# Two-layer sequence mixer network with dense and mixture-of-experts feed-forward

A Trainium2 kernel in raw Bass, and a series of changes to it. Each change is traced through the code, then its result is given.

The kernel runs 288 tokens through two layers, each with a mixer of gated convolution, token mixing, short convolution and pooling, followed by a dense feed-forward in the first layer and routed experts in the second. The sync queue streams weight chunks into a ring of six slots; the Scalar and Vector engines split each chunk into high and low parts, and the Tensor engine multiplies both parts into eight PSUM banks. GpSimd loads small parameters and convolution history, forms the sample taps, the pooling sums and the layer-norm roots, and stores the new state. Every engine runs its own program, and counting semaphores such as `z_act`, `z_dve`, `ln_rs`, `mapped_d` and `past_a` order one engine or transfer against another. The expert part loops over work items, at least one for each of the eight experts and up to four extra.

## The inputs

The reference program's inputs, by name, type and shape:

~~~text
x_prompt: float32 [1, 256, 1024]
x_sample: float32 [8, 4, 1024]
state_conv_a: float32 [2, 8, 30, 256]
state_conv_c: float32 [2, 8, 2, 256]
state_pool_d: float32 [2, 8, 15, 256]
ln_in_g: float32 [1024]
ln_in_b: float32 [1024]
w_in: float32 [2, 1024, 2048]
conv_a_w: float32 [2, 31, 256]
conv_a_b: float32 [2, 256]
ln_a_g: float32 [2, 256]
ln_a_b: float32 [2, 256]
ln_v_g: float32 [2, 256]
ln_v_b: float32 [2, 256]
w_s: float32 [2, 4, 128, 128]
b_s: float32 [2, 4, 128]
conv_c_w: float32 [2, 3, 256]
w_pool: float32 [2, 4, 64, 64]
pool_scale: float32 [2, 256]
w_out: float32 [2, 1024, 1024]
ln_mix_g: float32 [2, 1024]
ln_mix_b: float32 [2, 1024]
w_ff_gate: float32 [1, 1024, 3584]
w_ff_up: float32 [1, 1024, 3584]
w_ff_down: float32 [1, 3584, 1024]
w_router: float32 [1, 1024, 8]
w_e_gate: float32 [1, 8, 1024, 3584]
w_e_up: float32 [1, 8, 1024, 3584]
w_e_down: float32 [1, 8, 3584, 1024]
ln_ffn_g: float32 [2, 1024]
ln_ffn_b: float32 [2, 1024]
~~~

## The kernel

This version passes the check below. Parts that the changes do not touch are left out, as marked.

~~~python
from contextlib import ExitStack
import numpy as np
import concourse.bass as bass
from concourse import mybir
ALU = mybir.AluOpType
ACT = mybir.ActivationFunctionType
AX_X = mybir.AxisListType.X
F32 = mybir.dt.float32
F32R = mybir.dt.float32r
I32 = mybir.dt.int32
P = 128
DEPTH, D_MODEL, SEQ, DEC_BATCH, DEC_SEQ = 2, 1024, 256, 8, 4
N_SAMPLE = DEC_BATCH * DEC_SEQ
TOKENS = SEQ + N_SAMPLE
KB = D_MODEL // P
MB = 2
TAPS_A, TAPS_C, POOL_PAST = 31, 3, 15
PAST_A, PAST_C = TAPS_A - 1, TAPS_C - 1
HEADS, CHUNK = 4, 128
D_FF, N_EXPERTS = 3584, 8
FB = D_FF // P
ALPHA = (2.0 * DEPTH) ** 0.25
LN_EPS = 1e-5
TT = 3
TILE_ROWS = [P, P, TOKENS - 2 * P]
SLOTS = 6
SPLIT = 3
FPC = 2
CH = KB * FPC * P
GROUPS = FB // FPC
GC = 512
E_GROUPS = D_FF // GC
GB = GC // P
CPI = 6 * E_GROUPS
assert CPI % SLOTS == 0 and CPI % SPLIT == 0
W = 128
MAX_EXTRA = 2 * TOKENS // (W + 1)
LEVELS = (TOKENS - 1) // W
CAND = LEVELS * N_EXPERTS
N_ITEMS = N_EXPERTS + MAX_EXTRA + 1
LEN_A = PAST_A + SEQ + DEC_BATCH * (PAST_A + DEC_SEQ)
LEN_C = PAST_C + SEQ + DEC_BATCH * (PAST_C + DEC_SEQ)
LEN_D = POOL_PAST + SEQ + DEC_BATCH * (POOL_PAST + DEC_SEQ)
VEC = [("conv_a_w", TAPS_A * MB), ("conv_a_b", MB), ("ln_a_g", MB), ("ln_a_b", MB), ("ln_v_g", MB),
       ("ln_v_b", MB), ("conv_c_w", TAPS_C * MB), ("pool_scale", MB), ("ln_mix_g", KB),
       ("ln_mix_b", KB), ("ln_ffn_g", KB), ("ln_ffn_b", KB)]
VEC_LAYER = sum(n for _, n in VEC)
VEC_ALL = 2 * KB + DEPTH * VEC_LAYER
CST = [("ident", P), ("before", P), ("inv_count", MB * TOKENS), ("slot", W), ("rank8", N_EXPERTS),
       ("valid", TT), ("extra_no", MAX_EXTRA), ("earlier", CAND * CAND), ("cand_expert", CAND),
       ("cand_level", CAND)]
CST_ALL = sum(n for _, n in CST)
Z_BLOCKS = [2, 3, 0, 1, 6, 7, 4, 5, 14, 15, 12, 13, 8, 9, 10, 11]
Z_CHUNKS = [n // FPC for n in Z_BLOCKS[::FPC]]
Z_BY_ACT = [0, 1, 4, 5, 6, 7, 8, 9, 10, 11]
Z_BY_DVE = [2, 3, 12, 13, 14, 15]
LNS = ["in", "v0", "a0", "mix0", "ffn0", "v1", "a1", "mix1", "ffn1"]
LN_BLOCKS = {n: (MB if n[0] in "va" else KB) for n in LNS}
LN_AT = {n: sum(LN_BLOCKS[m] for m in LNS[:i]) for i, n in enumerate(LNS)}
def vec_at(name, layer=None):
    if layer is None:
        return {"ln_in_g": 0, "ln_in_b": KB}[name]
    at = 2 * KB + layer * VEC_LAYER
    for n, size in VEC:
        if n == name:
            return at
        at += size
    raise KeyError(name)
# ... lines 69 to 75 left out
def build(nc, t_in, t_out):
    ctx = ExitStack()
    with ctx:
        def sb(name, shape, dt=F32):
            return ctx.enter_context(nc.sbuf_tensor(name, shape, dt))
        def sem(name):
            return ctx.enter_context(nc.semaphore(name))
# ... lines 83 to 113 left out
        bank = [ctx.enter_context(nc.psum_tensor(f"bank{i}", [P, 512], F32)) for i in range(8)]
# ... lines 115 to 168 left out
        def const(name, dims=None):
            a, n = cst_at(name)
            v = cst[:, a:a + n]
            return v.rearrange("p (a b) -> p a b", a=dims) if dims else v
# ... lines 173 to 209 left out
        def prompt_of(ext, b, past):
            return ext[:, b, past:past + SEQ]
        def samples_of(ext, b, past, lo, hi):
            return ext[:, b, past + SEQ:].rearrange("p (s l) -> p s l", s=DEC_BATCH)[:, :, lo:hi]
        def sample_cols(v):
            return v[:, SEQ:TOKENS].rearrange("p (s l) -> p s l", s=DEC_BATCH)
        def in_chunk(w, c):
            return w[:, c * FPC * P:(c + 1) * FPC * P].rearrange("(k p) n -> p k n", p=P)
        def down_rows(w, c):
            return w[c * FPC * P:(c + 1) * FPC * P, :].rearrange("(k p) n -> p k n", p=P)
# ... lines 220 to 235 left out
        START = len(stream)
        DENSE_AT = len(Z_CHUNKS) + KB // FPC
        DOWN_AT = DENSE_AT + 2 * GROUPS
# ... lines 239 to 245 left out
        def arrived(eng, c):
            eng.wait_ge(ring_in[c % SLOTS], 16 * (c // SLOTS + 1))
        def item_arrived(eng, i, p):
            c = START + p
            eng.wait_ge(ring_in[c % SLOTS], i * (16 * CPI // SLOTS) + 16 * (c // SLOTS + 1))
        def slot_of(c):
            return ring[c % SLOTS][:, :].rearrange("p (k n) -> p k n", n=FPC * P)
        def down_of(c):
            return ring[c % SLOTS][:, :].rearrange("p (k n) -> p k n", n=D_MODEL)
# ... lines 255 to 260 left out
        CUT_AHEAD = 2
        def in_cuts(stage):
            return KB * ["in", "y0", "mix0", "ffn0", "y1"].index(stage)
        Y_ORDER = [6, 7, 4, 5, 2, 3, 0, 1]
        block = ctx.enter_context(nc.Block())
        @block.sync
        def _(sp):
            xt = t_in["x_t"].rearrange("(k p) t -> p k t", p=P)
            for half in range(2):
                sp.dma_start(h[:, 4 * half:4 * half + 4, :], xt[:, 4 * half:4 * half + 4, :]).then_inc(x_in, 16)
            for c, (src, _, _) in enumerate(stream):
                if c >= SLOTS:
                    sp.wait_ge(lo_done, c - SLOTS + 1)
                slot = down_of(c) if src.shape[2] == D_MODEL else slot_of(c)
                sp.dma_start(slot, src).then_inc(ring_in[c % SLOTS], 16)
            names = {"gate": "w_e_gate", "up": "w_e_up", "down": "w_e_down"}
            def load_item(i, expert):
                for p, (kind, g, half) in enumerate(item_chunks):
                    c = START + p
                    sp.wait_ge(lo_done, i * CPI + (c - SLOTS + 1))
                    w = t_in[names[kind]][0]
                    if kind == "down":
                        rows = GC // 2
                        at = g * GC + half * rows
                        src = w[bass.ds(expert, 1), at:at + rows, :]
                        slot = down_of(c)
                    else:
                        rows = D_MODEL // 2
                        src = w[bass.ds(expert, 1), half * rows:(half + 1) * rows, g * GC:(g + 1) * GC]
                        slot = ring[c % SLOTS][:, :].rearrange("p (k n) -> p k n", n=GC)
                    src = src.rearrange("e (k p) n -> p (e k) n", p=P)
                    sp.dma_start(slot, src).then_inc(ring_in[c % SLOTS], 16)
            with sp.Fori(0, N_EXPERTS) as i:
                load_item(i, i)
            sp.wait_ge(table_ready, 1)
            n_items = sp.value_load(table[0:1, 0:1], min_val=N_EXPERTS, max_val=N_EXPERTS + MAX_EXTRA)
            with sp.If(n_items > N_EXPERTS):
                with sp.Fori(N_EXPERTS, n_items) as i:
                    expert = sp.value_load(table[0:1, bass.ds(i - (N_EXPERTS - 1), 1)],
                                           min_val=0, max_val=N_EXPERTS - 1)
                    load_item(i, expert)
            y_out = t_out["y_t"].rearrange("(k p) t -> p k t", p=P)
            for half in range(2):
                sp.wait_ge(ln_out, LN_AT["ffn1"] + 4 * (half + 1))
                sp.dma_start(y_out[:, 4 * half:4 * half + 4, :], h[:, 4 * half:4 * half + 4, :]).then_inc(st_y, 16)
            sp.wait_ge(st_y, 32)
        @block.tensor
        def _(pe):
            mm = nc.tensor.matmul
            def ln_sums(name, x, sq, weights, ready):
                n, nb = LNS.index(name), LN_BLOCKS[name]
                for b in range(nb):
                    ready(b)
                    last = mm(bank[6][:, 0:TOKENS], weights[:, :], x[:, b, :], start=(b == 0), stop=(b == nb - 1))
                last.then_inc(ln_mean, 1)
                yield
                for b in range(nb):
                    pe.wait_ge(ln_sq, LN_AT[name] + b + 1)
                    last = mm(bank[7][:, 0:TOKENS], weights[:, :], sq[:, b, :], start=(b == 0), stop=(b == nb - 1))
                last.then_inc(ln_var, 1)
                yield
                pe.wait_ge(ln_rs, n + 1)
                for t in range(TT):
                    rows = TILE_ROWS[t]
                    last = mm(bank[7][:, t * P:t * P + rows], rstd_tok[0:rows, t:t + 1].broadcast_to([rows, P]),
                              ident[0:rows, 0:rows], start=True, stop=True)
                last.then_inc(ln_spread, 1)
                yield
            def large_ln(name, ready):
                for _ in ln_sums(name, r if name != "in" else h, sq_l, ones_model, ready):
                    pass
# ... lines 332 to 336 left out
            def z_block(layer, n, c0):
                if n % FPC == 0:
                    pe.wait_ge(lo_done, c0 + n // FPC + 1)
                if n >= 6:
                    if n - 6 in Z_BY_ACT:
                        pe.wait_ge(z_act, len(Z_BY_ACT) * layer + Z_BY_ACT.index(n - 6) + 1)
                    else:
                        pe.wait_ge(z_dve, len(Z_BY_DVE) * layer + Z_BY_DVE.index(n - 6) + 1)
                at = Z_BLOCKS[n] % FPC * P
                for k in range(KB):
                    if n == 0:
                        pe.wait_ge(in_lo_done, in_cuts("ffn0" if layer else "in") + k + 1)
                    last = w_parts(bank[n % 6][:, 0:TOKENS], c0 + n // FPC, k * FPC * P + at, x_hi[:, k, :],
                                   x_lo[:, k, :], k == 0, k == KB - 1)
                last.then_inc(z_ready, 1)
            def mixer(layer, c0):
                name_v, name_a = f"v{layer}", f"a{layer}"
                ln_v = ln_sums(name_v, gv, sq_s, ones_mix,
                               lambda b: pe.wait_ge(z_act, 10 * layer + 3 + b))
                ln_a = ln_sums(name_a, acc_a, sq_s, ones_mix,
                               lambda b: (pe.wait_ge(conv_a, MB * TAPS_A * (layer + 1)),
                                          pe.wait_ge(summed_s, 2 * MB * (layer + 1))))
                for n in range(8):
                    z_block(layer, n, c0)
                next(ln_v)
                for n in range(8, 11):
                    z_block(layer, n, c0)
                next(ln_v)
                for n in range(11, 13):
                    z_block(layer, n, c0)
                next(ln_v)
                for n in range(13, 16):
                    z_block(layer, n, c0)
                for b in range(MB):
                    pe.wait_ge(pool_step, 8 * (layer + 1))
                    pe.wait_ge(z_act, 10 * (layer + 1))
                    mm(bank[4 + b][:, 0:TOKENS], w_pool[:, layer, b, :], dd[:, b, :],
                       start=True, stop=True).then_inc(mapped_d, 1)
                pe.wait_ge(ln_out, LN_AT[name_v] + MB)
                for t in range(2):
                    for b in range(MB):
                        last = nc.tensor.transpose(bank[6][:, t * 256 + b * P:t * 256 + (b + 1) * P],
                                                   vn[:, b, t * P:(t + 1) * P], ident)
                last.then_inc(v_turned, 1)
                for b in range(MB):
                    last = nc.tensor.transpose(bank[7][0:N_SAMPLE, b * P:(b + 1) * P], vn[:, b, SEQ:TOKENS], ident)
                last.then_inc(v_turned, 1)
                pe.wait_ge(v_tok_dve, layer + 1)
                pe.wait_ge(v_tok_act, layer + 1)
                pe.wait_ge(z_dve, len(Z_BY_DVE) * layer + 4)
                for b in range(MB):
                    for half in range(2):
                        head, lo = 2 * b + half, 64 * half
                        for t in range(2):
                            mm(bank[b][lo:lo + 64, t * P:(t + 1) * P], v_tok[:, t, head * 64:head * 64 + 64],
                               ws_t[:, layer, head, :], start=True, stop=True)
                        last = mm(bank[b][lo:lo + 64, SEQ:TOKENS], v_tok[0:N_SAMPLE, 2, head * 64:head * 64 + 64],
                                  ws_s[:, layer, head, :], start=True, stop=True)
                    last.then_inc(mixed_b, 1)
                for _ in ln_a:
                    pass
                c1 = c0 + len(Z_CHUNKS)
                for d in range(KB):
                    if d % FPC == 0:
                        pe.wait_ge(lo_done, c1 + d // FPC + 1)
                    for j, k in enumerate(Y_ORDER):
                        if d == 0:
                            pe.wait_ge(in_lo_done, in_cuts(f"y{layer}") + j + 1)
                        if d == 0 and j == 0:
                            pe.wait_ge(ln_xn, LN_AT[name_a] + MB)
                        last = w_parts(bank[(6 + d) % 8][:, 0:TOKENS], c1 + d // FPC, k * FPC * P + d % FPC * P,
                                       x_hi[:, k, :], x_lo[:, k, :], j == 0, j == KB - 1)
                    last.then_inc(proj_ready, 1)
                return c1 + KB // FPC
            def dense(c0):
                for g in range(GROUPS):
                    for which, ready in ((0, gate_ready), (1, up_ready)):
                        c = c0 + 2 * g + which
                        pe.wait_ge(lo_done, c + 1)
                        for f in range(FPC * g, FPC * (g + 1)):
                            if f >= 3 and which == 0:
                                pe.wait_ge(act_done, f - 2)
                            for k in range(KB):
                                if g == 0:
                                    pe.wait_ge(in_lo_done, in_cuts("mix0") + k + 1)
                                last = w_parts(bank[2 * (f % 3) + which][:, 0:TOKENS], c,
                                               k * FPC * P + f % FPC * P, x_hi[:, k, :], x_lo[:, k, :],
                                               k == 0, k == KB - 1)
                            last.then_inc(ready, 1)
                c0 += 2 * GROUPS
                pe.wait_ge(act_done, FB)
                for f in range(FB):
                    c = c0 + f // FPC
                    if f % FPC == 0:
                        pe.wait_ge(lo_done, c + 1)
                    pe.wait_ge(act_lo_done, f + 1)
                    at = f % 2 * TOKENS
                    for d in range(KB):
                        last = w_parts(bank[(6 + d) % 8][:, 0:TOKENS], c, f % FPC * D_MODEL + d * P,
                                       ad_hi[:, at:at + TOKENS], ad_lo[:, at:at + TOKENS], f == 0, f == FB - 1)
                        if f == FB - 1:
                            last.then_inc(proj_ready, 1)
                    if f < FB - 1:
                        last.then_inc(down_chunk, 1)
                return c0 + GROUPS
            pe.wait_ge(ones_ready, 1)
            pe.wait_ge(x_in, 32)
            pe.wait_ge(cst_in, 16)
            large_ln("in", lambda b: None)
            pe.wait_ge(setup, 1)
            pe.wait_ge(par_in, PARAMS * 16)
            pe.wait_ge(cst_in, 16)
            c = mixer(0, 0)
            large_ln("mix0", lambda b: pe.wait_ge(r_ready, b + 1))
            c = dense(c)
            large_ln("ffn0", lambda b: pe.wait_ge(r_ready, KB + b + 1))
            c = mixer(1, c)
            large_ln("mix1", lambda b: pe.wait_ge(r_ready, 2 * KB + b + 1))
# ... lines 455 to 498 left out
            with pe.Fori(0, n_items) as i:
# ... lines 500 to 550 left out
                for d in range(KB):
# ... lines 552 to 557 left out
                    mm(bank[[2, 3, 6, 7][d % 4]][:, 0:TOKENS], y_tok[:, d * P:(d + 1) * P], scat[:, :],
                       start=True, stop=True).then_inc(scattered, 1)
            pe.wait_ge(added, n_items * KB + KB)
            large_ln("ffn1", lambda b: None)
        @block.scalar
        def _(act):
            A = nc.scalar.activation
            def v_at(name, layer, b):
                a = vec_at(name, layer) + b
                return vec[:, a:a + 1]
            def ln_squares(name, x, sq):
                for b in range(LN_BLOCKS[name]):
                    act.wait_ge(ln_xc, LN_AT[name] + b + 1)
                    A(sq[:, b, :], x[:, b, :], ACT.Square).then_inc(ln_sq, 1)
            def ln_gain(name, x, out, g, bias, func=ACT.Identity):
                for b in range(LN_BLOCKS[name]):
                    act.wait_ge(ln_xn, LN_AT[name] + b + 1)
                    A(out[:, b, :], x[:, b, :], func, scale=vec[:, g + b:g + b + 1],
                      bias=vec[:, bias + b:bias + b + 1]).then_inc(ln_out, 1)
            def z_out(layer, n, func, *outs):
                act.wait_ge(z_ready, 16 * layer + n + 1)
# ... lines 579 to 581 left out
                else:
                    A(outs[0], b[:, 0:SEQ], func)
                    last = A(outs[1], sample_cols(b), func)
                last.then_inc(z_act, 1)
            def cut(c):
                if c >= START:
                    item_arrived(act, 0, c - START)
                else:
                    arrived(act, c)
                if c >= SPLIT:
                    act.wait_ge(stream[c - SPLIT][1], stream[c - SPLIT][2])
                A(w_hi[c % SPLIT][:, :], ring[c % SLOTS][:, :], ACT.Copy).then_inc(hi_done, 1)
            def cut_rows(x, ks):
                for k in ks:
                    A(x_hi[:, k, :], x[:, k, :], ACT.Copy).then_inc(in_hi_done, 1)
            def mixer(layer, c0):
                for b in range(MB):
                    z_out(layer, b, ACT.Sigmoid, sig[:, b, :])
                cut(c0 + 3)
                cut(c0 + 4)
                for b in range(MB):
                    z_out(layer, 4 + b, ACT.Gelu, gv[:, b, :])
                cut(c0 + 5)
                for b in range(MB):
                    z_out(layer, 6 + b, ACT.Gelu, gu[:, b, :])
                cut(c0 + 6)
                if layer:
                    act.wait_ge(pool_step, 8)
                    act.wait_ge(st_d, 64)
                for b in range(MB):
                    z_out(layer, 8 + b, ACT.Copy, prompt_of(ext_d, b, POOL_PAST),
                          samples_of(ext_d, b, POOL_PAST, POOL_PAST, POOL_PAST + DEC_SEQ))
                cut(c0 + 7)
                ln_squares(f"v{layer}", gv, sq_s)
                for b in range(MB):
                    z_out(layer, 10 + b, ACT.Copy, cc[:, b, :])
                cut(c0 + 8)
                ln_gain(f"v{layer}", gv, vn, vec_at("ln_v_g", layer), vec_at("ln_v_b", layer))
                cut(c0 + 9)
                cut(c0 + 10)
                act.wait_ge(summed_s, 2 * MB * (layer + 1))
                for b in range(MB):
                    act.wait_ge(mapped_d, 2 * layer + b + 1)
                    A(y[:, 6 + b, :], bank[4 + b][:, 0:TOKENS], ACT.Copy,
                      scale=v_at("pool_scale", layer, b)).then_inc(y_d, 1)
                act.wait_ge(v_turned, 2 * layer + 2)
                A(v_tok[0:N_SAMPLE, 2, :], bank[7][0:N_SAMPLE, 0:MB * P], ACT.Copy).then_inc(v_tok_act, 1)
                act.wait_ge(y_d, 2 * (layer + 1))
                cut_rows(y, [6, 7])
                ln_squares(f"a{layer}", acc_a, sq_s)
                act.wait_ge(z_dve, len(Z_BY_DVE) * (layer + 1))
                cut_rows(y, [4, 5])
                act.wait_ge(y_b, 2 * (layer + 1))
                cut_rows(y, [2, 3])
                ln_gain(f"a{layer}", acc_a, y, vec_at("ln_a_g", layer), vec_at("ln_a_b", layer), ACT.Silu)
                act.wait_ge(ln_out, LN_AT[f"a{layer}"] + MB)
                cut_rows(y, [0, 1])
                for c in range(c0 + 11, c0 + 15):
                    if c < START + CUT_AHEAD:
                        cut(c)
            def large_ln(name, g, bias, cut_after=False):
                x = h if name == "in" else r
                ln_squares(name, x, sq_l)
                if name == "in":
                    cut(0)
                    cut(1)
                for b in range(KB):
                    act.wait_ge(ln_xn, LN_AT[name] + b + 1)
                    A(h[:, b, :], x[:, b, :], ACT.Identity, scale=vec[:, g + b:g + b + 1],
                      bias=vec[:, bias + b:bias + b + 1]).then_inc(ln_out, 1)
                    if cut_after and b:
                        act.wait_ge(ln_out, LN_AT[name] + b)
                        cut_rows(h, [b - 1])
                if cut_after:
                    act.wait_ge(ln_out, LN_AT[name] + KB)
                    cut_rows(h, [KB - 1])
            act.wait_ge(vec_in, 16)
            large_ln("in", vec_at("ln_in_g"), vec_at("ln_in_b"), True)
            cut(2)
# ... lines 661 to 670 left out
            for g in range(GROUPS):
                for f in range(FPC * g, FPC * (g + 1)):
                    act.wait_ge(act_done, f + 1)
                    if f >= 2:
                        act.wait_ge(down_chunk, f - 1)
                    A(ad_hi[:, f % 2 * TOKENS:(f % 2 + 1) * TOKENS], act_d[:, f, :], ACT.Copy).then_inc(act_hi_done, 1)
                if g:
                    cut(DOWN_AT + g + 2)
# ... lines 679 to 683 left out
            for t in range(TT):
                rows = TILE_ROWS[t]
                act.wait_ge(h_turned, 2 * t + 2)
                A(h_tok[0:rows, t, 512:1024], bank[3 + 2 * t][0:rows, :], ACT.Copy).then_inc(h_tok_act, 1)
            act.wait_ge(route, 5)
            A(col[:, 2, :], col[:, 2, :], ACT.Exp).then_inc(exp_done, 1)
            def tokens_hi(n):
                for half in range(2):
                    act.wait_ge(gathered, n * 2 + half + 1)
                    A(x_hi[:, 4 * half:4 * half + 4, 0:W], bank[2 + half][:, :].rearrange("p (k n) -> p k n", k=4),
                      ACT.Copy).then_inc(x_hi_done, 1)
            tokens_hi(0)
            act.wait_ge(table_ready, 1)
            n_items = act.value_load(table[0:1, 0:1], min_val=N_EXPERTS, max_val=N_EXPERTS + MAX_EXTRA)
            with act.Fori(0, n_items) as i:
                for p in range(CPI + 1):
                    for kind, g in before_split(p):
# ... lines 701 to 705 left out
                        if kind == "parts":
                            act.wait_ge(a_turned, i * E_GROUPS + g + 1)
                            A(a_hi, bank[6][:, :].rearrange("p (f n) -> p f n", f=GB),
                              ACT.Copy).then_inc(a_hi_done, 1)
                        if kind == "act" and g == 0:
                            act.wait_ge(sel_turned, i + 1)
                            A(scat[:, :], bank[7][:, 0:TOKENS], ACT.Copy).then_inc(scat_ready, 1)
                    if CUT_AHEAD <= p < CPI:
                        item_arrived(act, i, p)
                        act.wait_ge(chunk_done, i * CPI + p + 1)
                        A(w_hi[(START + p) % SPLIT][:, :], ring[(START + p) % SLOTS][:, :], ACT.Copy).then_inc(hi_done, 1)
                tokens_hi(i + 1)
                with act.If(i < n_items - 1):
                    for p in range(CUT_AHEAD):
                        item_arrived(act, i + 1, p)
                        act.wait_ge(chunk_done, i * CPI + CPI + p + 1)
                        A(w_hi[(START + p) % SPLIT][:, :], ring[(START + p) % SLOTS][:, :], ACT.Copy).then_inc(hi_done, 1)
                act.wait_ge(chunk_done, i * CPI + SPLIT + CPI)
                A(y_tok[:, 512:1024], bank[5][:, :], ACT.Copy).then_inc(yt_act, 1)
            large_ln("ffn1", vec_at("ln_ffn_g", 1), vec_at("ln_ffn_b", 1))
        @block.vector
        def _(dve):
            V = nc.vector
            def v_at(name, layer, b):
                a = vec_at(name, layer) + b
                return vec[:, a:a + 1]
# ... lines 732 to 735 left out
            def cut(c):
                dve.wait_ge(hi_done, c + 1)
                V.tensor_tensor(w_lo[c % SPLIT][:, :], ring[c % SLOTS][:, :], w_hi[c % SPLIT][:, :].bitcast(F32),
                                ALU.subtract).then_inc(lo_done, 1)
# ... lines 740 to 743 left out
            def cut_rows(x, stage, order):
                for j, k in enumerate(order):
                    cut_one(x, stage, j, k)
# ... lines 747 to 755 left out
            def ln_scale(name, x):
                dve.wait_ge(ln_spread, LNS.index(name) + 1)
                for b in range(LN_BLOCKS[name]):
                    V.tensor_tensor(x[:, b, :], x[:, b, :], bank[7][:, 0:TOKENS], ALU.mult).then_inc(ln_xn, 1)
            def residual(use, cuts={}):
                for d in range(KB):
                    dve.wait_ge(proj_ready, KB * use + d + 1)
                    V.scalar_tensor_tensor(out=r[:, d, :], in0=h[:, d, :], scalar=ALPHA,
                                           in1=bank[(6 + d) % 8][:, 0:TOKENS], op0=ALU.mult,
                                           op1=ALU.add).then_inc(r_ready, 1)
                    if d in cuts:
                        cut(cuts[d])
            def mixer(layer, c0):
                dve.wait_ge(past_a, 64 * (layer + 1))
                if layer:
                    dve.wait_ge(st_a, 64)
                for b in range(MB):
                    n = 2 + b
                    dve.wait_ge(z_ready, 16 * layer + n + 1)
                    dve.wait_ge(z_act, 10 * layer + b + 1)
                    V.tensor_tensor(prompt_of(ext_a, b, PAST_A), bank[n % 6][:, 0:SEQ], sig[:, b, 0:SEQ], ALU.mult)
                    V.tensor_tensor(samples_of(ext_a, b, PAST_A, PAST_A, PAST_A + DEC_SEQ),
# ... lines 778 to 781 left out
                def gated():
# ... lines 783 to 785 left out
                    for b in range(MB):
                        n = 12 + b
                        dve.wait_ge(z_ready, 16 * layer + n + 1)
                        dve.wait_ge(z_act, 10 * layer + 9 + b)
                        V.tensor_tensor(prompt_of(ext_c, b, PAST_C), bank[n % 6][:, 0:SEQ], cc[:, b, 0:SEQ], ALU.mult)
                        V.tensor_tensor(samples_of(ext_c, b, PAST_C, PAST_C, PAST_C + DEC_SEQ),
# ... lines 792 to 807 left out
                for tap in range(TAPS_A):
                    if tap in between:
                        between[tap]()
                    for b in range(MB):
# ... lines 812 to 820 left out
                        steps += 1
                dve.wait_ge(v_turned, 2 * layer + 1)
                V.tensor_copy(v_tok[:, 0:2, :], bank[6][:, :].rearrange("p (t n) -> p t n", t=2)).then_inc(v_tok_dve, 1)
                n_out = LEN_C - PAST_C
                for tap in range(TAPS_C):
# ... lines 826 to 838 left out
                    dve.wait_ge(conv_c, 6 * layer + 5 + b)
                    V.tensor_tensor(y[:, 4 + b, 0:SEQ], bank[n % 6][:, 0:SEQ], acc_c[:, b, 0:SEQ], ALU.mult)
                    rows = acc_c[:, b, SEQ + PAST_C:LEN_C].rearrange("p (s l) -> p s l", s=DEC_BATCH)[:, :, 0:DEC_SEQ]
                    V.tensor_tensor(sample_cols(y[:, 4 + b, :]), sample_cols(bank[n % 6]), rows,
                                    ALU.mult).then_inc(z_dve, 1)
                cut_rows(y, f"y{layer}", Y_ORDER[:2])
                for b in range(MB):
                    dve.wait_ge(mixed_b, 2 * layer + b + 1)
                    V.tensor_tensor(cc[:, b, :], bank[b][:, 0:TOKENS], bs[:, layer, b, :], ALU.add).then_inc(b_sum, 1)
                    dve.wait_ge(b_sum, 2 * layer + b + 1)
                    V.tensor_tensor(y[:, 2 + b, :], cc[:, b, :], gu[:, b, :], ALU.mult).then_inc(y_b, 1)
                cut(c0 + 10)
                ln_centre(f"a{layer}", acc_a)
# ... lines 852 to 866 left out
            ln_centre("in", h)
            dve.wait_ge(cst_in, 16)
            cut(0)
            cut(1)
            ln_variance("in")
            ln_scale("in", h)
            cut_rows(h, "in", range(KB))
            cut(2)
            dve.wait_ge(par_in, PARAMS * 16)
            mixer(0, 0)
            n = len(Z_CHUNKS)
            residual(0, {1: n + 3, 3: DENSE_AT, 5: DENSE_AT + 1})
            ln_centre("mix0", r)
            cut(DENSE_AT + 2)
            ln_variance("mix0")
# ... lines 882 to 911 left out
            def step(ins):
                steps[0] += 1
                ins.then_inc(route, 1)
                dve.wait_ge(route, steps[0])
            def over_experts(v):
                return v.unsqueeze(2).broadcast_to([P, TT, N_EXPERTS])
# ... lines 918 to 922 left out
            V.tensor_copy(logit[:, 0:2, :], bank[0][:, 0:16].rearrange("p (t e) -> p t e", t=2))
            V.tensor_copy(logit[0:N_SAMPLE, 2, :], bank[0][0:N_SAMPLE, 16:24]).then_inc(route, 1)
            steps[0] += 1
            dve.wait_ge(route, steps[0])
# ... lines 927 to 1005 left out
            def tokens_lo(n):
                for half in range(2):
                    dve.wait_ge(x_hi_done, n * 2 + half + 1)
                    V.tensor_tensor(x_lo[:, 4 * half:4 * half + 4, 0:W], bank[2 + half][:, :].rearrange("p (k n) -> p k n", k=4),
                                    x_hi[:, 4 * half:4 * half + 4, 0:W].bitcast(F32), ALU.subtract).then_inc(x_lo_done, 1)
            tokens_lo(0)
            n_items = dve.value_load(table[0:1, 0:1], min_val=N_EXPERTS, max_val=N_EXPERTS + MAX_EXTRA)
            with dve.Fori(0, n_items) as i:
# ... lines 1014 to 1019 left out
                for p in range(CPI + 1):
                    for kind, g in before_split(p):
# ... lines 1022 to 1028 left out
                        if kind == "parts":
                            dve.wait_ge(a_hi_done, i * E_GROUPS + g + 1)
                            V.tensor_tensor(a_lo, bank[6][:, :].rearrange("p (f n) -> p f n", f=GB),
                                            a_hi.bitcast(F32), ALU.subtract).then_inc(a_lo_done, 1)
                    if CUT_AHEAD <= p < CPI:
                        dve.wait_ge(hi_done, i * CPI + START + p + 1)
                        V.tensor_tensor(w_lo[(START + p) % SPLIT][:, :], ring[(START + p) % SLOTS][:, :],
                                        w_hi[(START + p) % SPLIT][:, :].bitcast(F32), ALU.subtract).then_inc(lo_done, 1)
                tokens_lo(i + 1)
                with dve.If(i < n_items - 1):
                    for p in range(CUT_AHEAD):
                        dve.wait_ge(hi_done, i * CPI + CPI + START + p + 1)
                        V.tensor_tensor(w_lo[(START + p) % SPLIT][:, :], ring[(START + p) % SLOTS][:, :],
                                        w_hi[(START + p) % SPLIT][:, :].bitcast(F32), ALU.subtract).then_inc(lo_done, 1)
                dve.wait_ge(chunk_done, i * CPI + SPLIT + CPI)
                V.tensor_copy(y_tok[:, 0:512], bank[4][:, :]).then_inc(yt_dve, 1)
                for d in range(KB):
                    dve.wait_ge(scattered, i * KB + d + 1)
                    V.tensor_tensor(r[:, d, :], r[:, d, :], bank[[2, 3, 6, 7][d % 4]][:, 0:TOKENS],
                                    ALU.add).then_inc(added, 1)
            ln_centre("ffn1", r)
            ln_variance("ffn1")
            ln_scale("ffn1", r)
        @block.gpsimd
        def _(pool):
            G = nc.gpsimd
            G.dma_start(vec[:, :], t_in["vec"]).then_inc(vec_in, 16)
            G.dma_start(cst[:, :], t_in["cst"]).then_inc(cst_in, 16)
            G.memset(w_pool[:, :, :, :], 0.0).then_inc(pool_set, 1)
            for layer in range(DEPTH):
                G.dma_start(ws_t[:, layer, :, :], t_in["ws_t"][layer].rearrange("h j i -> j h i")).then_inc(par_in, 16)
                G.dma_start(ws_s[:, layer, :, :], t_in["ws_s"][layer].rearrange("h j i -> j h i")).then_inc(par_in, 16)
                G.dma_start(bs[:, layer, :, :], t_in["bs_t"][layer].rearrange("(k p) t -> p k t", p=P)).then_inc(par_in, 16)
            G.dma_start(w_router[:, :, :], t_in["w_router"][0].rearrange("(k p) e -> p k e", p=P)).then_inc(par_in, 16)
            pool.wait_ge(pool_set, 1)
            for layer in range(DEPTH):
                for half in range(2):
                    lo = 64 * half
                    G.dma_start(w_pool[lo:lo + 64, layer, :, lo:lo + 64],
                                t_in["w_pool"][layer].rearrange("(b two) c d -> two c b d", two=2)[half]).then_inc(par_in, 16)
            def load_past(layer):
                for ext, past, src, done in ((ext_a, PAST_A, "past_a", past_a), (ext_c, PAST_C, "past_c", past_c),
# ... lines 1071 to 1077 left out
            load_past(0)
            pool.wait_ge(par_in, PARAMS * 16)
            for layer in range(DEPTH):
                G.affine_select(out=ws_t[:, layer, :, :], in_=ws_t[:, layer, :, :], compare_op=ALU.is_ge, fill=0.0,
                                base=0, pattern=[[0, HEADS], [1, CHUNK]], channel_multiplier=-1)
            w4 = ws_s[:, :, :, :].rearrange("p l h i -> p (l h) i")
            G.affine_select(out=w4, in_=w4, compare_op=ALU.is_ge, fill=0.0, base=0,
                            pattern=[[0, DEPTH * HEADS], [1, N_SAMPLE]], channel_multiplier=-1).then_inc(pool_set, 1)
            pool.wait_ge(pool_set, 2)
            w5 = ws_s[:, :, :, :].rearrange("p l h (s i) -> p (l h) s i", s=DEC_BATCH)
            G.affine_select(out=w5, in_=w5, compare_op=ALU.is_ge, fill=0.0, base=0,
                            pattern=[[0, DEPTH * HEADS], [-DEC_SEQ, DEC_BATCH], [0, DEC_SEQ]],
                            channel_multiplier=1).then_inc(setup, 1)
            def layer_norm_root(name):
                n = LNS.index(name)
                pool.wait_ge(ln_ve, n + 1)
                G.tensor_tensor(rstd_tok[:, :], var_tok[:, :], minus_half[:, :], ALU.pow).then_inc(ln_rs, 1)
            def pooling(layer):
                base = 8 * layer
                pool.wait_ge(past_d, 64 * (layer + 1))
                pool.wait_ge(z_act, 10 * layer + 8)
                n = LEN_D
                def add(dst, src, p0, b0, shift, lo):
                    return G.tensor_tensor(dst[p0:P, b0:MB, lo:n], src[p0:P, b0:MB, lo:n],
                                           src[p0:P, b0:MB, lo - shift:n - shift], ALU.add)
                add(sum_a, ext_d, 0, 0, 1, 1).then_inc(pool_step, 1)
                pool.wait_ge(pool_step, base + 1)
                add(sum_b, sum_a, 0, 0, 2, 3).then_inc(pool_step, 1)
                pool.wait_ge(pool_step, base + 2)
                add(sum_a, sum_b, 0, 1, 4, 7).then_inc(pool_step, 1)
                pool.wait_ge(pool_step, base + 3)
                add(sum_b, sum_a, 64, 1, 8, 15).then_inc(pool_step, 1)
                pool.wait_ge(pool_step, base + 4)
                inv = const("inv_count", MB)
                for lo, s in ((0, sum_a), (64, sum_b)):
                    hi = lo + 64
                    G.tensor_tensor(dd[lo:hi, :, 0:SEQ], s[lo:hi, :, POOL_PAST:POOL_PAST + SEQ],
                                    inv[lo:hi, :, 0:SEQ], ALU.mult)
                    for b in range(MB):
                        last = G.tensor_tensor(sample_cols(dd[:, b, :])[lo:hi],
                                               samples_of(s, b, POOL_PAST, POOL_PAST, POOL_PAST + DEC_SEQ)[lo:hi],
                                               sample_cols(inv[:, b, :])[lo:hi], ALU.mult)
                    last.then_inc(pool_step, 1)
                pool.wait_ge(pool_step, base + 6)
                G.tensor_tensor(dd[:, :, 0:SEQ], dd[:, :, 0:SEQ], ext_d[:, :, POOL_PAST:POOL_PAST + SEQ],
                                ALU.subtract).then_inc(pool_step, 1)
                for b in range(MB):
                    last = G.tensor_tensor(sample_cols(dd[:, b, :]), sample_cols(dd[:, b, :]),
                                           samples_of(ext_d, b, POOL_PAST, POOL_PAST, POOL_PAST + DEC_SEQ), ALU.subtract)
                last.then_inc(pool_step, 1)
            def store_rows(layer, ext, past, name, done):
                for b in range(MB):
                    G.dma_start(t_out[name + "_p"][layer, b * P:(b + 1) * P], ext[:, b, SEQ:SEQ + past]).then_inc(done, 16)
                    G.dma_start(t_out[name + "_s"][layer, b * P:(b + 1) * P],
                                samples_of(ext, b, past, DEC_SEQ, DEC_SEQ + past)).then_inc(done, 16)
            layer_norm_root("in")
            pool.wait_ge(cst_in, 16)
            pool.wait_ge(ones_ready, 2)
            for layer in range(DEPTH):
                pool.wait_ge(z_dve, 6 * layer + 2)
                at = vec_at("conv_a_w", layer)
                for b in range(MB):
                    taps = vec[:, at + b:at + b + MB * (TAPS_A - 1) + 1:MB]
                    for l in range(DEC_SEQ):
                        last = G.tensor_tensor(prod_s[b][:, :, l, :], samples_of(ext_a, b, PAST_A, l, l + TAPS_A),
                                               taps.unsqueeze(1).broadcast_to([P, DEC_BATCH, TAPS_A]), ALU.mult)
                    last.then_inc(prods, 1)
                pooling(layer)
                store_rows(layer, ext_a, PAST_A, "conv_a", st_a)
                store_rows(layer, ext_d, POOL_PAST, "pool_d", st_d)
                layer_norm_root(f"v{layer}")
                layer_norm_root(f"a{layer}")
                pool.wait_ge(z_dve, 6 * layer + 4)
                store_rows(layer, ext_c, PAST_C, "conv_c", st_c)
                pool.wait_ge(ln_out, LN_AT[f"v{layer}"] + MB)
                for b in range(MB):
                    G.dma_start(t_out["v_p"][layer, b * P:(b + 1) * P], vn[:, b, SEQ - CHUNK:SEQ]).then_inc(st_v, 16)
                    G.dma_start(t_out["v_s"][layer, b * P:(b + 1) * P], vn[:, b, SEQ:TOKENS]).then_inc(st_v, 16)
                if layer + 1 < DEPTH:
                    pool.wait_ge(z_dve, 6 * layer + 6)
                    for s in (st_a, st_c, st_d):
                        pool.wait_ge(s, 64 * (layer + 1))
                    load_past(layer + 1)
                layer_norm_root(f"mix{layer}")
                layer_norm_root(f"ffn{layer}")
            for s in (st_a, st_c, st_d, st_v):
                pool.wait_ge(s, 64 * DEPTH)
PARAMS = 3 * DEPTH + 1 + 2 * DEPTH
_OUTS = {"y_t": (D_MODEL, TOKENS), "conv_a_p": (DEPTH, MB * P, PAST_A), "conv_a_s": (DEPTH, MB * P, DEC_BATCH, PAST_A),
# ... lines 1167 to 1169 left out
def constants():
# ... lines 1171 to 1176 left out
    c["slot"] = np.tile(np.arange(W), (P, 1))
    c["rank8"] = np.tile(N_EXPERTS - np.arange(N_EXPERTS), (P, 1))
    c["valid"] = np.stack([np.arange(P) < n for n in TILE_ROWS], 1)
    c["extra_no"] = np.tile(np.arange(MAX_EXTRA), (P, 1))
    c["earlier"] = np.tile(np.tril(np.ones((CAND, CAND)), -1).reshape(-1), (P, 1))
    c["cand_expert"] = np.tile(np.arange(CAND) % N_EXPERTS, (P, 1))
    c["cand_level"] = np.tile(np.arange(CAND) // N_EXPERTS, (P, 1))
    return np.concatenate([c[n].reshape(P, size) for n, size in CST], axis=1).astype(np.float32)
def kernel(**inputs):
# ... lines 1186 to 1198 left out
    arrays["ws_s"] = np.tile(x["w_s"][:, :, :DEC_SEQ, :DEC_SEQ].transpose(0, 1, 3, 2), (1, 1, DEC_BATCH, DEC_BATCH))
    bias = np.concatenate([x["b_s"], x["b_s"], np.tile(x["b_s"][:, :, :DEC_SEQ], (1, 1, DEC_BATCH))], axis=2)
# ... lines 1201 to 1205 left out
    t_in = {k[3:]: nc.dram_tensor(k, v.shape, F32, kind="ExternalInput").ap() for k, v in arrays.items()}
    t_out = {k: nc.dram_tensor(f"out_{k}", s, F32, kind="ExternalOutput").ap() for k, s in _OUTS.items()}
# ... lines 1208 to 1212 left out
    def prompt_rows(name):
        return got[f"out_{name}_p"].transpose(0, 2, 1)[:, None]
    def sample_rows(name):
        return got[f"out_{name}_s"].transpose(0, 2, 3, 1)
# ... lines 1217 to 1221 left out
~~~

## The check

Each version is built for the chip and then run in the instruction-level simulator with its race detector on. The run must end, and the outputs must be finite and agree with the reference within bounds. A version can fail by a data race (a PSUM bank conflict among them), a semaphore race, a deadlock, NaN or inf, wrong values, a read of memory that it has not written, or a refusal by the build. The simulator fills memory that was never written with NaN and refuses most reads of bytes that still belong to an earlier tile.

## Change 1, to the kernel above

~~~diff
--- before.py
+++ after.py
@@ -842,6 +842,7 @@
                     V.tensor_tensor(sample_cols(y[:, 4 + b, :]), sample_cols(bank[n % 6]), rows,
                                     ALU.mult).then_inc(z_dve, 1)
                 cut_rows(y, f"y{layer}", Y_ORDER[:2])
+                dve.wait_ge(par_in, PARAMS * 16)
                 for b in range(MB):
                     dve.wait_ge(mixed_b, 2 * layer + b + 1)
                     V.tensor_tensor(cc[:, b, :], bank[b][:, 0:TOKENS], bs[:, layer, b, :], ALU.add).then_inc(b_sum, 1)
@@ -872,7 +873,7 @@
             ln_scale("in", h)
             cut_rows(h, "in", range(KB))
             cut(2)
-            dve.wait_ge(par_in, PARAMS * 16)
+            dve.wait_ge(vec_in, 16)
             mixer(0, 0)
             n = len(Z_CHUNKS)
             residual(0, {1: n + 3, 3: DENSE_AT, 5: DENSE_AT + 1})
~~~

The change moves the Vector engine's wait on par_in from before mixer(0, 0) to just before bs is read, and puts a wait on vec_in in its old place. Two things are to be checked: whether every loaded parameter that the Vector engine reads before the new par_in wait is covered by vec_in or another wait, and whether each read of bs follows the full par_in count.

`PARAMS` is 3 * 2 + 1 + 2 * 2 = 11, and the eleven transfers that raise `par_in` fill `ws_t`, `ws_s`, `bs`, `w_router` and `w_pool`. In the printed mixer `ws_t`, `ws_s` and `w_pool` are operands of Tensor engine matmuls, behind that engine's own `par_in` wait. The Vector engine's printed mixer reads only `bs` among the five. Its per-channel weights come through `v_at` from `vec`, which has one transfer and a count of 16; `dve.wait_ge(vec_in, 16)` now precedes `mixer(0, 0)`. The history in `ext_a` is counted on `past_a`, never on `par_in`, and `dve.wait_ge(past_a, 64 * (layer + 1))` still opens the mixer.

The only printed read of `bs` is in the `mixed_b` loop, and the moved wait stands directly before that loop, for 11 * 16 = 176. No other printed transfer raises `par_in`, so 176 needs all eleven to have landed. GpSimd issues them after nothing but its own `pool_set` of 1, so the wait must end. In the second layer the count already stands.

Verdict: it passes the check.

Result: the version passed the check.

## Change 2, on top of change 1

~~~diff
--- before.py
+++ after.py
@@ -268,6 +268,8 @@
             xt = t_in["x_t"].rearrange("(k p) t -> p k t", p=P)
             for half in range(2):
                 sp.dma_start(h[:, 4 * half:4 * half + 4, :], xt[:, 4 * half:4 * half + 4, :]).then_inc(x_in, 16)
+            sp.dma_start(vec[:, :], t_in["vec"]).then_inc(vec_in, 16)
+            sp.dma_start(cst[:, :], t_in["cst"]).then_inc(cst_in, 16)
             for c, (src, _, _) in enumerate(stream):
                 if c >= SLOTS:
                     sp.wait_ge(lo_done, c - SLOTS + 1)
@@ -320,6 +322,8 @@
                 last.then_inc(ln_var, 1)
                 yield
                 pe.wait_ge(ln_rs, n + 1)
+                if name == "in":
+                    pe.wait_ge(cst_in, 16)
                 for t in range(TT):
                     rows = TILE_ROWS[t]
                     last = mm(bank[7][:, t * P:t * P + rows], rstd_tok[0:rows, t:t + 1].broadcast_to([rows, P]),
@@ -367,11 +371,6 @@
                 next(ln_v)
                 for n in range(13, 16):
                     z_block(layer, n, c0)
-                for b in range(MB):
-                    pe.wait_ge(pool_step, 8 * (layer + 1))
-                    pe.wait_ge(z_act, 10 * (layer + 1))
-                    mm(bank[4 + b][:, 0:TOKENS], w_pool[:, layer, b, :], dd[:, b, :],
-                       start=True, stop=True).then_inc(mapped_d, 1)
                 pe.wait_ge(ln_out, LN_AT[name_v] + MB)
                 for t in range(2):
                     for b in range(MB):
@@ -381,6 +380,8 @@
                 for b in range(MB):
                     last = nc.tensor.transpose(bank[7][0:N_SAMPLE, b * P:(b + 1) * P], vn[:, b, SEQ:TOKENS], ident)
                 last.then_inc(v_turned, 1)
+                pe.wait_ge(setup, 1)
+                pe.wait_ge(par_in, PARAMS * 16)
                 pe.wait_ge(v_tok_dve, layer + 1)
                 pe.wait_ge(v_tok_act, layer + 1)
                 pe.wait_ge(z_dve, len(Z_BY_DVE) * layer + 4)
@@ -393,6 +394,11 @@
                         last = mm(bank[b][lo:lo + 64, SEQ:TOKENS], v_tok[0:N_SAMPLE, 2, head * 64:head * 64 + 64],
                                   ws_s[:, layer, head, :], start=True, stop=True)
                     last.then_inc(mixed_b, 1)
+                for b in range(MB):
+                    pe.wait_ge(pool_step, 8 * (layer + 1))
+                    pe.wait_ge(z_act, 10 * (layer + 1))
+                    mm(bank[4 + b][:, 0:TOKENS], w_pool[:, layer, b, :], dd[:, b, :],
+                       start=True, stop=True).then_inc(mapped_d, 1)
                 for _ in ln_a:
                     pass
                 c1 = c0 + len(Z_CHUNKS)
@@ -441,11 +447,7 @@
                 return c0 + GROUPS
             pe.wait_ge(ones_ready, 1)
             pe.wait_ge(x_in, 32)
-            pe.wait_ge(cst_in, 16)
             large_ln("in", lambda b: None)
-            pe.wait_ge(setup, 1)
-            pe.wait_ge(par_in, PARAMS * 16)
-            pe.wait_ge(cst_in, 16)
             c = mixer(0, 0)
             large_ln("mix0", lambda b: pe.wait_ge(r_ready, b + 1))
             c = dense(c)
@@ -766,7 +768,6 @@
                     if d in cuts:
                         cut(cuts[d])
             def mixer(layer, c0):
-                dve.wait_ge(past_a, 64 * (layer + 1))
                 if layer:
                     dve.wait_ge(st_a, 64)
                 for b in range(MB):
@@ -1036,13 +1037,15 @@
                         V.tensor_tensor(w_lo[(START + p) % SPLIT][:, :], ring[(START + p) % SLOTS][:, :],
                                         w_hi[(START + p) % SPLIT][:, :].bitcast(F32), ALU.subtract).then_inc(lo_done, 1)
                 tokens_lo(i + 1)
-                with dve.If(i < n_items - 1):
-                    for p in range(CUT_AHEAD):
+                def cut_next(p):
+                    with dve.If(i < n_items - 1):
                         dve.wait_ge(hi_done, i * CPI + CPI + START + p + 1)
                         V.tensor_tensor(w_lo[(START + p) % SPLIT][:, :], ring[(START + p) % SLOTS][:, :],
                                         w_hi[(START + p) % SPLIT][:, :].bitcast(F32), ALU.subtract).then_inc(lo_done, 1)
+                cut_next(0)
                 dve.wait_ge(chunk_done, i * CPI + SPLIT + CPI)
                 V.tensor_copy(y_tok[:, 0:512], bank[4][:, :]).then_inc(yt_dve, 1)
+                cut_next(1)
                 for d in range(KB):
                     dve.wait_ge(scattered, i * KB + d + 1)
                     V.tensor_tensor(r[:, d, :], r[:, d, :], bank[[2, 3, 6, 7][d % 4]][:, 0:TOKENS],
@@ -1053,8 +1056,6 @@
         @block.gpsimd
         def _(pool):
             G = nc.gpsimd
-            G.dma_start(vec[:, :], t_in["vec"]).then_inc(vec_in, 16)
-            G.dma_start(cst[:, :], t_in["cst"]).then_inc(cst_in, 16)
             G.memset(w_pool[:, :, :, :], 0.0).then_inc(pool_set, 1)
             for layer in range(DEPTH):
                 G.dma_start(ws_t[:, layer, :, :], t_in["ws_t"][layer].rearrange("h j i -> j h i")).then_inc(par_in, 16)
@@ -1104,6 +1105,7 @@
                 add(sum_a, ext_d, 0, 0, 1, 1).then_inc(pool_step, 1)
                 pool.wait_ge(pool_step, base + 1)
                 add(sum_b, sum_a, 0, 0, 2, 3).then_inc(pool_step, 1)
+                layer_norm_root(f"v{layer}")
                 pool.wait_ge(pool_step, base + 2)
                 add(sum_a, sum_b, 0, 1, 4, 7).then_inc(pool_step, 1)
                 pool.wait_ge(pool_step, base + 3)
@@ -1135,6 +1137,7 @@
             pool.wait_ge(cst_in, 16)
             pool.wait_ge(ones_ready, 2)
             for layer in range(DEPTH):
+                pool.wait_ge(past_a, 64 * (layer + 1))
                 pool.wait_ge(z_dve, 6 * layer + 2)
                 at = vec_at("conv_a_w", layer)
                 for b in range(MB):
@@ -1144,10 +1147,9 @@
                                                taps.unsqueeze(1).broadcast_to([P, DEC_BATCH, TAPS_A]), ALU.mult)
                     last.then_inc(prods, 1)
                 pooling(layer)
+                layer_norm_root(f"a{layer}")
                 store_rows(layer, ext_a, PAST_A, "conv_a", st_a)
                 store_rows(layer, ext_d, POOL_PAST, "pool_d", st_d)
-                layer_norm_root(f"v{layer}")
-                layer_norm_root(f"a{layer}")
                 pool.wait_ge(z_dve, 6 * layer + 4)
                 store_rows(layer, ext_c, PAST_C, "conv_c", st_c)
                 pool.wait_ge(ln_out, LN_AT[f"v{layer}"] + MB)
~~~

The change moves the vec and cst loads to the sync queue, relocates several waits, issues the w_pool matmuls after the mixed_b ones, reorders layer_norm_root calls and splits a look-ahead cut into cut_next. Two things are to be checked: whether the Tensor and Scalar engines' waits on v_tok_act and mapped_d form no cycle, and whether every read of loaded ext_a columns follows past_a.

On the Tensor engine the mixer now issues the transposes, which bring `v_turned` to 2, and then waits for `setup`, `par_in`, `v_tok_dve` of 1 and `v_tok_act` of 1. The `mixed_b` matmuls follow, and only after them the two `w_pool` matmuls, the sole source of `mapped_d`. The Scalar engine's mixer is unchanged. After `cut(c0 + 10)` it waits for `summed_s`, then for `mapped_d` of 1 at b = 0, and the `v_tok` copy that raises `v_tok_act` stands below that loop.

So the Tensor engine needs `v_tok_act` of 1, which the Scalar engine gives after `mapped_d` of 2, and the Tensor engine gives even the first `mapped_d` only after `v_tok_act` of 1. Both counts stay at 0 in the first layer. The Vector engine's cut of rows 6 and 7 of `y` stops too, since the Scalar engine's `cut_rows(y, [6, 7])` is behind the same wait.

The GpSimd products and `store_rows` of `ext_a` follow `pool.wait_ge(past_a, 64 * (layer + 1))`; that place holds, but the circle remains.

Verdict: it deadlocks.

Result: the version deadlocked.

~~~text
DeadlockException: Deadlock detected!
simulate(): machine quiescent with 20 timeline(s) still parked — deadlock:
  core 0 I-1244: parked on SemWait { wait: SyncWait { sync_type: semaphore, id: 133, ant_name: Some("v_tok_act"), wait_mode: sem_ge_imm, wait_value: Some(1), wait_reg: None }, receive_overhead_ns: 12 }
  core 0 I-5421: parked on SemWait { wait: SyncWait { sync_type: semaphore, id: 138, ant_name: Some("mapped_d"), wait_mode: sem_ge_imm, wait_value: Some(1), wait_reg: None }, receive_overhead_ns: 8 }
  core 0 I-5423: parked on DeviceAcquire { device: Engine { engine: Activation, component: WAIT_STAGE }, role: OTHER, parts: DeviceParts { mask: 65535, mode: 0 } }
  core 0 I-5425: parked on DeviceAcquire { device: Engine { engine: Activation, component: WAIT_STAGE }, role: OTHER, parts: DeviceParts { mask: 65535, mode: 0 } }
[cut]
~~~

## Change 3, on top of change 1

~~~diff
--- before.py
+++ after.py
@@ -268,6 +268,8 @@
             xt = t_in["x_t"].rearrange("(k p) t -> p k t", p=P)
             for half in range(2):
                 sp.dma_start(h[:, 4 * half:4 * half + 4, :], xt[:, 4 * half:4 * half + 4, :]).then_inc(x_in, 16)
+            sp.dma_start(vec[:, :], t_in["vec"]).then_inc(vec_in, 16)
+            sp.dma_start(cst[:, :], t_in["cst"]).then_inc(cst_in, 16)
             for c, (src, _, _) in enumerate(stream):
                 if c >= SLOTS:
                     sp.wait_ge(lo_done, c - SLOTS + 1)
@@ -320,6 +322,8 @@
                 last.then_inc(ln_var, 1)
                 yield
                 pe.wait_ge(ln_rs, n + 1)
+                if name == "in":
+                    pe.wait_ge(cst_in, 16)
                 for t in range(TT):
                     rows = TILE_ROWS[t]
                     last = mm(bank[7][:, t * P:t * P + rows], rstd_tok[0:rows, t:t + 1].broadcast_to([rows, P]),
@@ -367,11 +371,6 @@
                 next(ln_v)
                 for n in range(13, 16):
                     z_block(layer, n, c0)
-                for b in range(MB):
-                    pe.wait_ge(pool_step, 8 * (layer + 1))
-                    pe.wait_ge(z_act, 10 * (layer + 1))
-                    mm(bank[4 + b][:, 0:TOKENS], w_pool[:, layer, b, :], dd[:, b, :],
-                       start=True, stop=True).then_inc(mapped_d, 1)
                 pe.wait_ge(ln_out, LN_AT[name_v] + MB)
                 for t in range(2):
                     for b in range(MB):
@@ -381,6 +380,8 @@
                 for b in range(MB):
                     last = nc.tensor.transpose(bank[7][0:N_SAMPLE, b * P:(b + 1) * P], vn[:, b, SEQ:TOKENS], ident)
                 last.then_inc(v_turned, 1)
+                pe.wait_ge(setup, 1)
+                pe.wait_ge(par_in, PARAMS * 16)
                 pe.wait_ge(v_tok_dve, layer + 1)
                 pe.wait_ge(v_tok_act, layer + 1)
                 pe.wait_ge(z_dve, len(Z_BY_DVE) * layer + 4)
@@ -393,6 +394,11 @@
                         last = mm(bank[b][lo:lo + 64, SEQ:TOKENS], v_tok[0:N_SAMPLE, 2, head * 64:head * 64 + 64],
                                   ws_s[:, layer, head, :], start=True, stop=True)
                     last.then_inc(mixed_b, 1)
+                for b in range(MB):
+                    pe.wait_ge(pool_step, 8 * (layer + 1))
+                    pe.wait_ge(z_act, 10 * (layer + 1))
+                    mm(bank[4 + b][:, 0:TOKENS], w_pool[:, layer, b, :], dd[:, b, :],
+                       start=True, stop=True).then_inc(mapped_d, 1)
                 for _ in ln_a:
                     pass
                 c1 = c0 + len(Z_CHUNKS)
@@ -441,11 +447,7 @@
                 return c0 + GROUPS
             pe.wait_ge(ones_ready, 1)
             pe.wait_ge(x_in, 32)
-            pe.wait_ge(cst_in, 16)
             large_ln("in", lambda b: None)
-            pe.wait_ge(setup, 1)
-            pe.wait_ge(par_in, PARAMS * 16)
-            pe.wait_ge(cst_in, 16)
             c = mixer(0, 0)
             large_ln("mix0", lambda b: pe.wait_ge(r_ready, b + 1))
             c = dense(c)
@@ -619,13 +621,13 @@
                 ln_gain(f"v{layer}", gv, vn, vec_at("ln_v_g", layer), vec_at("ln_v_b", layer))
                 cut(c0 + 9)
                 cut(c0 + 10)
+                act.wait_ge(v_turned, 2 * layer + 2)
+                A(v_tok[0:N_SAMPLE, 2, :], bank[7][0:N_SAMPLE, 0:MB * P], ACT.Copy).then_inc(v_tok_act, 1)
                 act.wait_ge(summed_s, 2 * MB * (layer + 1))
                 for b in range(MB):
                     act.wait_ge(mapped_d, 2 * layer + b + 1)
                     A(y[:, 6 + b, :], bank[4 + b][:, 0:TOKENS], ACT.Copy,
                       scale=v_at("pool_scale", layer, b)).then_inc(y_d, 1)
-                act.wait_ge(v_turned, 2 * layer + 2)
-                A(v_tok[0:N_SAMPLE, 2, :], bank[7][0:N_SAMPLE, 0:MB * P], ACT.Copy).then_inc(v_tok_act, 1)
                 act.wait_ge(y_d, 2 * (layer + 1))
                 cut_rows(y, [6, 7])
                 ln_squares(f"a{layer}", acc_a, sq_s)
@@ -766,7 +768,6 @@
                     if d in cuts:
                         cut(cuts[d])
             def mixer(layer, c0):
-                dve.wait_ge(past_a, 64 * (layer + 1))
                 if layer:
                     dve.wait_ge(st_a, 64)
                 for b in range(MB):
@@ -1053,8 +1054,6 @@
         @block.gpsimd
         def _(pool):
             G = nc.gpsimd
-            G.dma_start(vec[:, :], t_in["vec"]).then_inc(vec_in, 16)
-            G.dma_start(cst[:, :], t_in["cst"]).then_inc(cst_in, 16)
             G.memset(w_pool[:, :, :, :], 0.0).then_inc(pool_set, 1)
             for layer in range(DEPTH):
                 G.dma_start(ws_t[:, layer, :, :], t_in["ws_t"][layer].rearrange("h j i -> j h i")).then_inc(par_in, 16)
@@ -1104,6 +1103,7 @@
                 add(sum_a, ext_d, 0, 0, 1, 1).then_inc(pool_step, 1)
                 pool.wait_ge(pool_step, base + 1)
                 add(sum_b, sum_a, 0, 0, 2, 3).then_inc(pool_step, 1)
+                layer_norm_root(f"v{layer}")
                 pool.wait_ge(pool_step, base + 2)
                 add(sum_a, sum_b, 0, 1, 4, 7).then_inc(pool_step, 1)
                 pool.wait_ge(pool_step, base + 3)
@@ -1135,6 +1135,7 @@
             pool.wait_ge(cst_in, 16)
             pool.wait_ge(ones_ready, 2)
             for layer in range(DEPTH):
+                pool.wait_ge(past_a, 64 * (layer + 1))
                 pool.wait_ge(z_dve, 6 * layer + 2)
                 at = vec_at("conv_a_w", layer)
                 for b in range(MB):
@@ -1144,10 +1145,9 @@
                                                taps.unsqueeze(1).broadcast_to([P, DEC_BATCH, TAPS_A]), ALU.mult)
                     last.then_inc(prods, 1)
                 pooling(layer)
+                layer_norm_root(f"a{layer}")
                 store_rows(layer, ext_a, PAST_A, "conv_a", st_a)
                 store_rows(layer, ext_d, POOL_PAST, "pool_d", st_d)
-                layer_norm_root(f"v{layer}")
-                layer_norm_root(f"a{layer}")
                 pool.wait_ge(z_dve, 6 * layer + 4)
                 store_rows(layer, ext_c, PAST_C, "conv_c", st_c)
                 pool.wait_ge(ln_out, LN_AT[f"v{layer}"] + MB)
~~~

The change moves the vec and cst loads to the sync queue, relocates several waits, issues the w_pool matmuls after the mixed_b ones, copies v_tok before the mapped_d waits and reorders layer_norm_root calls. Two things are to be checked: whether every read of loaded ext_a columns follows past_a, and whether the Tensor and Scalar engines' waits on v_tok_act and mapped_d form no cycle.

Each of the eight samples has 34 columns in `ext_a`: 30 of history, and columns 30 to 33, which the Vector engine's gate writes. The printed readers of history are GpSimd's: the products take columns l to l + 30, and `store_rows` takes 4 to 33. Both stand behind `pool.wait_ge(past_a, 64 * (layer + 1))`. The gate reads no history, its columns do not overlap the loaded ones, and the samples' taps are GpSimd's products, not the Vector engine's.

In layer 0 the Tensor engine raises `v_turned` to 2, waits for `v_tok_act` of 1, issues `mixed_b`, then the matmuls that raise `mapped_d`. The Scalar engine waits for `v_turned` of 2, copies and raises `v_tok_act`, and only then waits for `mapped_d`. The transposes need `ln_out` from `ln_gain`, earlier on the Scalar engine. Both programs run in one direction.

`ln_rs` still gets 1 + 2 * 4 = 9. The root for v sits inside `pooling`, but the Tensor engine's three `ln_v` steps precede its `pool_step` wait. `vec_in` and `cst_in` count one transfer each, and `ident` is read behind the new `cst_in` wait.

Verdict: it passes the check.

Result: the version passed the check.
